# A change to a kernel

A Trainium2 kernel in Tile for eight cores. Each change is traced through the code before it is run; then its result is given, and at the end why.

## The inputs

From the reference program:

~~~python
D_MODEL = 1024
BATCH = 1
SEQ = 512
DEPTH = 1
DEC_BATCH = 1
DEC_SEQ = 256
PAST_LEN = 128
GRID_W = 64
EPS = 1e-6
POOL_WIDTH = D_MODEL // 2
POOL_WINDOWS = (2, 4, 8, 16)
POOL_GROUPS = len(POOL_WINDOWS)
POOL_GROUP_DIM = POOL_WIDTH // POOL_GROUPS
HEAD_DIM = 64
N_Q_HEADS = 8
N_KV_HEADS = 2
GQA_GROUP = N_Q_HEADS // N_KV_HEADS
ATTN_WIDTH = N_Q_HEADS * HEAD_DIM
KV_WIDTH = N_KV_HEADS * HEAD_DIM
MIX_WIDTH = POOL_WIDTH + ATTN_WIDTH
IN_WIDTH = POOL_WIDTH + ATTN_WIDTH + 2 * KV_WIDTH
ROPE_HALF = HEAD_DIM // 2
ROPE_THETA = 10000.0
ATTN_SCALE = 1.0 / math.sqrt(HEAD_DIM)
Q_BLOCK = 128
PEER_HEADS = 8
PEER_NKEYS = 128
PEER_EXPERTS = PEER_NKEYS * PEER_NKEYS
PEER_KEY_DIM = 256
PEER_HALF = PEER_KEY_DIM // 2
PEER_TOPK = 16
PEER_CHUNK = 128
kernel_name = "hymba_pool_gqa_peer_encoder"
_drawn_inputs = setup_float32
def setup_float32(seed: int = 0) -> dict:
    key = jax.random.key(0)
    ks = jax.random.split(key, 15)
    f32 = jnp.float32
    nrm = lambda k, shape, s: jax.random.normal(k, shape, f32) * s
    return {
        "x_prompt": nrm(ks[0], (BATCH, SEQ, D_MODEL), 1.0),
        "x_sample": nrm(ks[1], (DEC_BATCH, DEC_SEQ, D_MODEL), 1.0),
        "norm1_g": 1.0 + nrm(ks[2], (DEPTH, D_MODEL), 0.02),
        "w_in": nrm(ks[3], (DEPTH, D_MODEL, IN_WIDTH), D_MODEL ** -0.5),
        "pool_w": nrm(ks[4], (DEPTH, POOL_GROUPS, POOL_GROUP_DIM, POOL_GROUP_DIM), POOL_GROUP_DIM ** -0.5),
        "pool_scale": 1.0 + nrm(ks[5], (DEPTH, POOL_WIDTH), 0.02),
        "q_norm_g": 1.0 + nrm(ks[6], (DEPTH, HEAD_DIM), 0.02),
        "k_norm_g": 1.0 + nrm(ks[7], (DEPTH, HEAD_DIM), 0.02),
        "w_out": nrm(ks[8], (DEPTH, MIX_WIDTH, D_MODEL), MIX_WIDTH ** -0.5),
        "norm2_g": 1.0 + nrm(ks[9], (DEPTH, D_MODEL), 0.02),
        "peer_wq": nrm(ks[10], (DEPTH, D_MODEL, PEER_HEADS * PEER_KEY_DIM), D_MODEL ** -0.5),
        "peer_subkeys": nrm(ks[11], (DEPTH, PEER_HEADS, 2, PEER_NKEYS, PEER_HALF), PEER_HALF ** -0.5),
        "peer_u": nrm(ks[12], (DEPTH, PEER_EXPERTS, D_MODEL), D_MODEL ** -0.5),
        "peer_v": nrm(ks[13], (DEPTH, PEER_EXPERTS, D_MODEL), PEER_HEADS ** -0.5),
    }
def setup_float32(seed=0):
    import zlib
    import numpy as np
    out = dict(_drawn_inputs(seed))
    spreads = {}
    factors = {'norm1_g': 2.779, 'pool_scale': 8.216, 'q_norm_g': 8.0, 'k_norm_g': 8.0, 'norm2_g': 21.362}
    for name, (base, spread) in spreads.items():
        noise = np.random.default_rng([zlib.crc32(name.encode()), seed]).standard_normal(out[name].shape)
        drawn = base * np.exp(spread * noise) if base else spread * noise
        out[name] = __import__('jax').numpy.asarray(drawn.astype(out[name].dtype))
    for name, factor in factors.items():
        out[name] = (out[name] * factor).astype(out[name].dtype)
    return out
def setup_inputs():
    return {k: jnp.asarray(v).astype(jnp.bfloat16) for k, v in setup_float32(0).items()}
~~~

## The kernel

This version passes the check below. Parts that the changes do not touch are left out, as marked.

~~~python
import numpy as np
from concourse import mybir, bass
F32 = mybir.dt.float32
F16 = mybir.dt.float16
BF16 = mybir.dt.bfloat16
I32 = mybir.dt.int32
ALU = mybir.AluOpType
ACTF = mybir.ActivationFunctionType
AX = mybir.AxisListType
GROUPS = [list(range(8))]
NC = 8
PP, SS = 64, 32
T = PP + SS
EPS = 1e-6
WINDOWS = (2, 4, 8, 16)
STAIR = ((0, 1, 16), (1, 2, 8), (2, 4, 5), (4, 8, 3), (8, 16, 1))
NCAND = sum((a1 - a0) * n for a0, a1, n in STAIR)
def input_shard_spec():
    chip = ("core_a", "core_b", "hbm")
    return {
        "peer_wq": (None, None, chip),
        "peer_subkeys": (None, chip, None, None, None),
# ... lines 23 to 33 stand in the diff
        sin = np.concatenate([-np.sin(ar), np.sin(ar), -np.sin(ac), np.sin(ac)], 1)
        tab[c] = np.concatenate([cos, sin], 1)
    return tab
def band_tables():
    tab = np.zeros((NC, 128, 4, T), np.float32)
# ... lines 39 to 45 stand in the diff
                if start + own + i < n:
# ... lines 47 to 53 stand in the diff
                    tab[c, base_row + i, g, col0 + i] -= 1.0
    return tab.astype(np.float16)
def bc(ap, shape, axis):
    return ap.unsqueeze(axis).to_broadcast(shape)
def kernel(tc, ins, outs):
    nc = tc.nc
    v, s, g, pe, sp = nc.vector, nc.scalar, nc.gpsimd, nc.tensor, nc.sync
    rope_d = nc.inline_tensor(rope_tables(), name="rope_tab")
    band_d = nc.inline_tensor(band_tables(), name="band_tab")
    id16_d = nc.inline_tensor(np.eye(128, dtype=np.float16), name="id16_tab")
    xp, xs_in = ins["x_prompt"], ins["x_sample"]
# ... lines 65 to 67 left out
    with ExitStack() as es:
        cp = es.enter_context(tc.sbuf_pool(name="const", bufs=1))
        big = es.enter_context(tc.sbuf_pool(name="big", bufs=1))
        pa = es.enter_context(tc.psum_pool(name="psA", bufs=2))
        pb = es.enter_context(tc.psum_pool(name="psB", bufs=4))
        kvP_all = big.tile([128, 2, NC, PP], F16, name="kvP_all")
        kvS_all = big.tile([128, 2, NC, SS], F16, name="kvS_all")
        xnP_all = big.tile([128, NC, 8, PP], F16, name="xnP_all")
        xnS_all = big.tile([128, NC, 8, SS], F16, name="xnS_all")
        sel = big.tile([128, 3, T], F16, name="sel")
        G_all = [big.tile([128, NC, 256], F16, name=f"G_all{j}") for j in range(6)]
        rcv = [big.tile([128, NC, 128], F16, name=f"rcv{j}") for j in range(6)]
        xnP_f, xnS_f = (t[:].rearrange("p r k t -> p (r k t)").bitcast(BF16) for t in (xnP_all, xnS_all))
# ... lines 81 to 105 stand in the diff
        for i in range(4):
            sp.dma_start(out=wA[:, 2 * i:2 * i + 2, 512:1024], in_=wi_r[:, 2 * i:2 * i + 2, 512:1024])
        for i in range(2):
            sp.dma_start(out=wA[:, 4 * i:4 * i + 4, 0:512], in_=wi_r[:, 4 * i:4 * i + 4, 0:512])
        qkg = cp.tile([T, 2, 64], BF16, name="qkg")
        def load_g(i, nm, n):
            g.dma_start(out=grow[i][0:n, :], in_=ins[nm][0, :].rearrange("(k p) -> k p", p=128))
        load_g(0, "norm1_g", 8)
# ... lines 114 to 125 stand in the diff
        load_g(1, "norm2_g", 8)
        pw = cp.tile([128, 4, 128], BF16, name="pw")
        g.dma_start(out=pw[:], in_=pool_w[0].rearrange("g i o -> i g o"))
        u_r = u[0].rearrange("(a p) d -> p a d", p=128)
        uR = []
        for j in range(6):
            f = G_all[j][:].rearrange("p r f -> p (r f)").bitcast(BF16)
            uR += [f[:, 0:1024], f[:, 1024:2048]]
        uR += [rcv[j][:].rearrange("p r f -> p (r f)").bitcast(BF16) for j in range(4)]
        def load_u(eng, i):
            if i < 6:
                f = G_all[i][:].rearrange("p r f -> p (r f)").bitcast(BF16).rearrange("p (a d) -> p a d", a=2)
                eng.dma_start(out=f, in_=u_r[:, 2 * i:2 * i + 2, :])
            else:
                for a in (2 * i, 2 * i + 1):
                    eng.dma_start(out=uR[a], in_=u_r[:, a, :])
        wB = big.tile([128, 8, 1024], BF16, name="wB", tag="wB")
# ... lines 143 to 145 left out
        eps = cp.tile([128, 1], F32, name="eps")
        v.memset(eps[:], EPS)
        ln64 = cp.tile([128, 1], F32, name="ln64")
        v.memset(ln64[:], -4.1588830833596715)
        ones = cp.tile([128, 128], BF16, name="ones")
        v.memset(ones[:], 1.0)
        idb = cp.tile([128, 128], BF16, name="idb")
        idf = cp.tile([128, 128], F32, name="idf")
        iota8 = cp.tile([128, 128, 8], F16, name="iota8")
        iotai = cp.tile([128, 4, 128], I32, name="iotai")
        uT = [big.tile([128, 8, 128], BF16, name=f"uT{a}") for a in range(16)]
        skT = big.tile([128, 2, 128], BF16, name="skT")
        half = [0]
        def fill(eng, n=1):
            for _ in range(n):
                a, h = divmod(half[0], 2)
                if a == 16:
                    return
                pt = pb.tile([128, 4, 128], BF16, name="ptu", tag="b")
                for k in range(4):
# ... lines 166 to 171 stand in the diff
        kvT = [cp.tile([128, 2, n], F16, name=f"kvT{n}") for n in (PP, SS)]
        with tc.sbuf_pool(name="mixer", bufs=1) as mp:
            v.tensor_copy(idb[:], id16)
            def gain(i, n):
                pg = pb.tile([128, n], BF16, name="pg", tag="b")
                pe.transpose(pg[:], grow[i][0:n, :], idb[0:n, 0:n])
                gT = cp.tile([128, n], F32, name=f"gT{i}")
                v.tensor_copy(gT[:], pg[:])
                return gT[:]
            g1 = gain(0, 8)
            hT = []
            for i in (0, 1):
                xT = pb.tile([128, 4, T], F32, name="xT", tag="b")
                for k in range(4):
                    pe.matmul(xT[:, k, :], x[0:T, (4 * i + k) * 128:(4 * i + k + 1) * 128], id16[0:T, 0:T], start=True, stop=True)
                h = mp.tile([128, 4, 128], F16, name=f"hT{i}")
                v.tensor_tensor(h[:, :, 0:T], xT[:], bc(g1[:, 4 * i:4 * i + 4], [128, 4, T], 2), ALU.mult)
                hT.append(h)
            junk = mp.tile([128, 1024], BF16, name="junk")
            ss1 = mp.tile([T, 1], F32, name="ss1")
            s.activation(junk[0:T, :], x[0:T, :], ACTF.Square, accum_out=ss1[:])
            L1 = mp.tile([T, 1], F32, name="L1")
            s.activation(L1[:], ss1[:], ACTF.Ln, scale=1.0 / 1024, bias=eps[0:T, :])
            rsq = mp.tile([T, 1], F32, name="rsq")
            s.activation(rsq[:], L1[:], ACTF.Exp, scale=-1.0, bias=ln64[0:T, :])
            rs1 = mp.tile([T, 1], F32, name="rs1")
            s.activation(rs1[:], L1[:], ACTF.Exp, scale=-0.5)
            lrs = mp.tile([T, 1], F32, name="lrs")
            v.tensor_scalar(lrs[:], L1[:], -0.5, None, ALU.mult)
            tabs = [mp.tile([T, 2, 64], F32, name=f"tabs{i}") for i in (0, 1)]
            def make_tabs(i, sc):
                v.scalar_tensor_tensor(tabs[i][:, 0, :], rope[:, 0:64], sc, qkg[:, i, :], ALU.mult, ALU.mult)
                for b in (0, 1):
                    f = lambda ap, bb: ap.rearrange("p (c b f) -> p c b f", c=2, b=2)[:, :, bb, :]
                    v.scalar_tensor_tensor(f(tabs[i][:, 1, :], b), f(rope[:, 64:128], b), sc, f(qkg[:, i, :], 1 - b),
# ... lines 207 to 215 stand in the diff
                for b in (0, 1):
                    f = lambda ap, bb: ap.rearrange("p (h c b f) -> p h c b f", c=2, b=2, f=16)[:, :, :, bb, :]
                    sn = f(tabs[ti][:, 1, :], b).to_broadcast([T, nh, 2, 16])
                    v.tensor_tensor(f(t2[:].rearrange("p h d -> p (h d)"), b), f(z, 1 - b), sn, ALU.mult)
                if between:
                    between()
                v.tensor_tensor(t1[:], z.rearrange("p (h d) -> p h d", d=64),
                                bc(tabs[ti][:, 0, :], [T, nh, 64], 1), ALU.mult)
                v.tensor_tensor(t1[:], t1[:], t2[:], ALU.add)
                return t1
            def head_scale(ss, nh, nm):
                rr = mp.tile([T, nh], F32, name="rr" + nm)
                s.activation(rr[:], ss, ACTF.Ln, scale=rsq[:], bias=eps[0:T, :])
                s.activation(rr[:], rr[:], ACTF.Exp, scale=-0.5, bias=lrs[:])
                return rr
            kv16 = mp.tile([T, 2, 128], F16, name="kv16")
# ... lines 232 to 239 stand in the diff
            ptk = pb.tile([128, 2, T], F16, name="ptk", tag="b")
            for k in range(8):
                if k == 6:
                    for i in (0, 1):
                        pe.transpose(ptk[:, i, :], kv16[:, i, :], id16[0:T, 0:T])
# ... lines 245 to 254 stand in the diff
            wait_kv = [send(dst[:], kt[:], repeat="R p c t -> S p c R t") for dst, kt in zip((kvP_all, kvS_all), kvT)]
            load_u(sp, 0)
            for i in range(2):
                sp.dma_start(out=wB[:, 4 * i:4 * i + 4, :], in_=wo_r[:, 4 * i:4 * i + 4, :])
            sp.dma_start(out=wqt[:], in_=wq[0].rearrange("(k p) n -> p k n", p=128))
            sp.dma_start(out=skR[:], in_=sk[0, 0].rearrange("p k e -> k p e"))
            for i in (1, 2, 3, 4):
# ... lines 262 to 270 stand in the diff
            q16 = [mp.tile([T, 2, 2, 64], F16, name=f"q16{hh}") for hh in (0, 1)]
# ... lines 272 to 308 stand in the diff
                for kv in (0, 1):
                    r = slice(kv * 64, kv * 64 + 64)
                    ps = pa.tile([128, 512], F32, name="sp2", tag=f"a{kv}")
# ... lines 312 to 318 stand in the diff
            nm = [mp.tile([128, 1], F32, name=f"nm{i}") for i in range(6)]
            l = [mp.tile([128, 1], F32, name=f"l{i}") for i in range(6)]
            dg = [mp.tile([128, 128], F16, name=f"dg{i}") for i in range(6)]
            def smax(i):
                v.tensor_reduce(nm[i][:], S[i], AX.X, ALU.max, negate=True)
                s.activation(p[i][:], S[i], ACTF.Exp, bias=nm[i][:], accum_out=l[i][:])
            def diag(i):
                v.reciprocal(l[i][:], l[i][:])
                v.tensor_scalar(dg[i][:], id16, l[i][:], None, ALU.mult)
            pps = [None] * 6
            def transp(i):
                pps[i] = pb.tile([128, nblk[i], 128], F32, name="ptp", tag="b")
                for b in range(nblk[i]):
# ... lines 332 to 347 stand in the diff
                pe.matmul(ps[:], qTs[r].rearrange("p h t -> p (h t)"),
# ... lines 349 to 383 stand in the diff
                    pe.matmul(ops[:, 2 * kv + j].rearrange("p h t -> p (h t)"), V2[:, b, kv].rearrange("p r d -> p (r d)"),
                              PT[i][:, b, :], start=b == 0, stop=b == 3)
            mixA = mp.tile([128, 4, T], F16, name="mixA")
            for h in (0, 1):
                r = slice(h * 64, h * 64 + 64)
                (s.copy if h else v.tensor_copy)(mixA[r, :, 0:PP], ops[r, :, h, :])
            ops2 = pb.tile([128, 2, 2, 2, 32], F32, name="ops2", tag="b")
            for kv in (0, 1):
                for b in range(2):
                    pe.matmul(ops2[:, kv].rearrange("p a h t -> p (a h t)"), V2[:, 4 + b, kv].rearrange("p r d -> p (r d)"),
                              PT[4 + kv][:, b, :], start=b == 0, stop=b == 1)
            for h in (0, 1):
# ... lines 396 to 404 stand in the diff
            for dh in (0, 1):
                for db in range(4):
                    for k in range(4):
                        pe.matmul(x1T[dh][:, db, 0:T], wB[:, 4 + k, (4 * dh + db) * 128:(4 * dh + db + 1) * 128], mixA[:, k, :],
                                  start=False, stop=k == 3 and db == 3)
                s.activation(sqx[dh][:], x1T[dh][:, :, 0:T], ACTF.Square)
                v.tensor_tensor(xg[dh][:], x1T[dh][:, :, 0:T], bc(g2[:, 4 * dh:4 * dh + 4], [128, 4, T], 2), ALU.mult)
            for db in range(8):
                pe.matmul(ss2[:], ones[:], sqx[db // 4][:, db % 4, :], start=db == 0, stop=db == 7)
            rs2 = mp.tile([128, T], F32, name="rs2")
            s.activation(rs2[:], ss2[:], ACTF.Ln, scale=1.0 / 1024, bias=eps[:])
            s.activation(rs2[:], rs2[:], ACTF.Exp, scale=-0.5)
            for dst, t0, t1 in ((xnTS, PP, T), (xnTP, 0, PP)):
                for dh in (0, 1):
                    v.tensor_tensor(dst[:, 4 * dh:4 * dh + 4, :], xg[dh][:, :, t0:t1], bc(rs2[:, t0:t1], [128, 4, t1 - t0], 1), ALU.mult)
                if t0:
                    wait_S = send(xnS_all[:], xnTS[:], repeat="R p k t -> S p R k t")
                else:
                    wait_P = send(xnP_all[:], xnTP[:], repeat="R p k t -> S p R k t")
            for i in (0, 1):
                s.copy(x1s[:, :, 4 * i:4 * i + 4].rearrange("p t b -> p b t"), x1T[i][:, :, 0:T])
        v.memset(uR[10][0:1, 0:1], 0.0)
        for i in range(5, 8):
            load_u(sp, i)
        v_r = vv[0].rearrange("(a p) d -> p a d", p=128)
        vA = big.tile([128, 10, 1024], BF16, name="vA", tag="wA")
        for i in range(2):
            sp.dma_start(out=vA[:, 5 * i:5 * i + 5, :], in_=v_r[:, 5 * i:5 * i + 5, :])
        vB = big.tile([128, 6, 1024], BF16, name="vB", tag="wB")
        sp.dma_start(out=vB[:], in_=v_r[:, 10:16, :])
        def vblk(a):
            return vA[:, a, :] if a < 10 else vB[:, a - 10, :]
        for i in range(8):
            fill(s if i % 2 else v)
        pts = pb.tile([128, 2, 128], BF16, name="skp", tag="b")
        for i in range(2):
# ... lines 441 to 446 stand in the diff
        def head_q(dst, src, n):
            for hf in (0, 1):
                ps = pb.tile([128, n], F32, name="qps", tag="b")
                for k in range(8):
                    pe.matmul(ps[:], wqt[:, k, hf * 128:(hf + 1) * 128], src[:, :, k, :], start=k == 0, stop=k == 7)
                (v.tensor_copy if hf else s.copy)(dst[:, hf, :], ps[:])
        sE = rp.tile([128, 6, 2, 128], I32, name="sE")
        sv = rp.tile([128, 6, 2, 16], F32, name="sv")
        def top(tl, src):
            ps = pb.tile([128, 2, 2, 128], F32, name="sps", tag="b")
            for jj, t in enumerate(tl):
                for hf in (0, 1):
                    pe.matmul(ps[:, jj, hf, :], src[:, hf, (t % 4) * 128:(t % 4) * 128 + 128], skT[:, hf, :], start=True, stop=True)
            v.scalar_tensor_tensor(sE[:, tl[0]:tl[0] + 2].rearrange("p a c b -> p (a c b)"),
                                   ps[:].bitcast(I32).rearrange("p a c b -> p (a c b)"), -128,
                                   iotai[:].rearrange("p a b -> p (a b)"), ALU.bitwise_and, ALU.bitwise_or)
            rows = [(sE[:, t, hf, :].bitcast(F32), sv[:, t, hf, :]) for t in tl for hf in (0, 1)]
            tmp = [rp.tile([128, 128], F32, name="tmp", tag="tmp", bufs=4) for _ in rows]
# ... lines 465 to 468 left out
            for (row, o), t in zip(rows, tmp):
                v.max(out=o[:, 8:16], in_=t[:])
        wait_S()
        head_q(qT2[1], xnS_all, 256)
        fill(s, 2)
        top((4, 5), qT2[1])
        wait_P()
# ... lines 476 to 482 stand in the diff
            v.tensor_scalar(c1[:], svi[:, :, 0, :], 127, 7, ALU.bitwise_and, ALU.logical_shift_left)
            v.tensor_scalar(c2[:], svi[:, :, 1, :], 127, None, ALU.bitwise_and)
            mx = rp.tile([128, 6, 1], F32, name="mx")
            v.tensor_scalar(mx[:], sv[:, :, 0, 0:1], 1.0 / 64, None, ALU.add)
            d1 = rp.tile([128, 6, 16], F32, name="d1")
            d2 = rp.tile([128, 6, 16], F32, name="d2")
            v.tensor_tensor(d1[:], sv[:, :, 0, :], mx[:].to_broadcast([128, 6, 16]), ALU.subtract)
            v.tensor_tensor(d2[:], sv[:, :, 1, :], sv[:, :, 1, 0:1].to_broadcast([128, 6, 16]), ALU.subtract)
            cand = rp.tile([128, 6, NCAND], F32, name="cand")
            code = rp.tile([128, 6, NCAND], I32, name="code")
            off = 0
            for a0, a1, nb in STAIR:
                na = a1 - a0
                shp = [128, 6, na, nb]
                for dst, p1, p2, op in ((cand, d1, d2, ALU.add), (code, c1, c2, ALU.bitwise_or)):
                    v.tensor_tensor(dst[:, :, off:off + na * nb].rearrange("p h (a b) -> p h a b", a=na),
                                    p1[:, :, a0:a1].unsqueeze(3).to_broadcast(shp),
                                    p2[:, :, 0:nb].unsqueeze(2).to_broadcast(shp), op)
                off += na * nb
            v.scalar_tensor_tensor(cand[:].bitcast(I32).rearrange("p a b -> p (a b)"),
                                   cand[:].bitcast(I32).rearrange("p a b -> p (a b)"), -16384,
                                   code[:].rearrange("p a b -> p (a b)"), ALU.bitwise_and, ALU.bitwise_or)
            cv = rp.tile([128, 6, 16], F32, name="cv")
            rest = rp.tile([128, 6, NCAND], F32, name="rest")
            for h in range(6):
                v.max(out=cv[:, h, 0:8], in_=cand[:, h, :])
            for h in range(6):
                v.match_replace(out=rest[:, h, :], in_to_replace=cv[:, h, 0:8], in_values=cand[:, h, :], imm_value=-3.0e38)
            for h in range(6):
                v.max(out=cv[:, h, 8:16], in_=rest[:, h, :])
# ... lines 513 to 518 stand in the diff
            v.reciprocal(cw[:], cw[:])
            v.scalar_tensor_tensor(cw[:].rearrange("p a b -> p (a b)"), th[:].rearrange("p a b -> p (a b)"), 1.0,
                                   cw[:].rearrange("p a b -> p (a b)"), ALU.add, ALU.mult)
            ii = rp.tile([128, 2, 6, 16], I32, name="ii")
            v.tensor_scalar(ii[:, 0], cvi, 7, 127, ALU.logical_shift_right, ALU.bitwise_and)
            v.tensor_scalar(ii[:, 1], cvi, 127, None, ALU.bitwise_and)
            sel_t = rp.tile([128, 6, 3, 16], F16, name="sel_t")
            v.tensor_copy(sel_t[:, :, 0:2, :].rearrange("p h i k -> p i h k"), ii[:])
            zs = rp.tile([128, 6, 1], F32, name="zs")
# ... lines 528 to 533 stand in the diff
            selT = rp.tile([48, NC, T], F16, name="selT")
            v.tensor_copy(selT[:, :, 0:PP], pts[:, 0:4, :].rearrange("p a (b t) -> p (a b) t", b=2))
            v.tensor_copy(selT[:, :, PP:T], pts[:, 4:6, :].rearrange("p a (b t) -> p (a b) t", b=4))
            return send(sel[:], selT[:].rearrange("p s t -> p (s t)"), rearrange="R (i k) (S t) -> S (R k) i t", sizes={"i": 3})
        gp = es.enter_context(tc.sbuf_pool(name="gates", bufs=2))
        x1g = cp.tile([128, 6, 128], F32, name="x1g")
        waits = [None] * 6
        def gate_batches():
            for j in range(6):
                gs = big.tile([128, 128, 16], F16, name="gs", tag="uraw", bufs=3)
                for hf in (0, 1):
                    t0 = 16 * j + 8 * hf
                    oo = (rp, big)[hf].tile([128, 2, 128, 8], F16, name="oo", tag=("sE", "wqt")[hf])
                    o1, o2 = oo[:, 0], oo[:, 1]
                    shp = [128, 128, 8]
                    v.tensor_tensor(o2, iota8[:], bc(sel[:, 1, t0:t0 + 8], shp, 1), ALU.is_equal)
                    v.tensor_tensor(o1, iota8[:], bc(sel[:, 0, t0:t0 + 8], shp, 1), ALU.is_equal)
                    v.tensor_tensor(o1, o1, bc(sel[:, 2, t0:t0 + 8], shp, 1), ALU.mult)
                    for q in (0, 1):
                        ps = pb.tile([128, 4, 128], F32, name="gps", tag="b")
                        for i in range(4):
                            pe.matmul(ps[:, i, :], o2[:, :, 4 * q + i], o1[:, :, 4 * q + i], start=True, stop=True)
                        t1 = 8 * hf + 4 * q
                        s.copy(gs[:, :, t1:t1 + 4].rearrange("p i t -> p t i"), ps[:])
                        if (hf, q) == (1, 1):
# ... lines 559 to 583 stand in the diff
                        pe.transpose(ps[:, j, :], x1s[:, 16 * (3 * jj + j):16 * (3 * jj + j) + 16, :].rearrange("p t b -> p (t b)"), idf[:])
                    s.copy(x1g[:, 3 * jj:3 * jj + 3, :], ps[:])
        def product(j):
            waits[j]()
            at = big.tile([128, 16, NC, 16], F16, name="at", tag="uraw", bufs=3)
            o = 16 * j if j < 4 else 16 * (j - 4)
            hv = hidg[:, :, 0:512] if j < 4 else hidg[:, :, 512:768]
            hv = hv.rearrange("p a (r t) -> p a r t", r=NC)[:, :, :, o:o + 16]
            gv = G_all[j][:].rearrange("p r (a t) -> p a r t", a=16)
            v.tensor_tensor(at[:], hv, gv, ALU.mult)
            return at
        def finish(j):
            rwaits[j]()
            sm = gp.tile([128, 128], F32, name="sm", tag="sm")
# ... lines 598 to 631 stand in the diff
~~~

## The check

Each version is built for the chip and then run in the instruction-level simulator with its race detector on. The run must end, and the outputs must be finite and agree with the reference within bounds. A version can fail by a data race, a semaphore race, a deadlock, NaN or inf, wrong values, a read of memory that it has not written, or a refusal by the build. The simulator fills memory that was never written with NaN and refuses most reads of bytes that still belong to an earlier tile. Tile gives a tile its slot at its first write; tiles of one tag take their slots in the order in which the code first writes them, while other ready work may be reordered; a deadlock over slots is found when the kernel is built.

## Change 1, to the kernel above

~~~diff
--- before.py
+++ after.py
@@ -23,11 +23,12 @@
         "peer_u": (None, chip, None),
         "peer_v": (None, chip, None),
     }
+SORD = np.concatenate([np.arange(0, SS, 2), np.arange(1, SS, 2)])
 def rope_tables():
     inv = 1.0 / (10000.0 ** (np.arange(0, 32, 2, dtype=np.float32) / 32))
     tab = np.zeros((NC, T, 128), np.float32)
     for c in range(NC):
-        pos = np.concatenate([PP * c + np.arange(PP), SS * c + np.arange(SS)])
+        pos = np.concatenate([PP * c + np.arange(PP), SS * c + SORD])
         row, col = (pos // 64).astype(np.float32), (pos % 64).astype(np.float32)
         ar, ac = row[:, None] * inv, col[:, None] * inv
         cos = np.concatenate([np.cos(ar), np.cos(ar), np.cos(ac), np.cos(ac)], 1)
@@ -39,7 +40,8 @@
     for c in range(NC):
         for n, own, base_row, halo_row, col0 in ((512, PP, 0, T, 0), (256, SS, PP, T + 16, PP)):
             start = own * c
-            where = {start + i: base_row + i for i in range(own)}
+            order = np.arange(own) if own == PP else SORD
+            where = {start + int(t): base_row + i for i, t in enumerate(order)}
             for i in range(8):
                 if start - 8 + i >= 0:
                     where[start - 8 + i] = halo_row + i
@@ -47,7 +49,7 @@
                     where[start + own + i] = halo_row + 8 + i
             for g, w in enumerate(WINDOWS):
                 for i in range(own):
-                    t = start + i
+                    t = start + int(order[i])
                     lo, hi = max(t - w // 2, 0), min(t + w - w // 2, n)
                     for s in range(lo, hi):
                         tab[c, where[s], g, col0 + i] += 1.0 / (hi - lo)
@@ -81,25 +83,33 @@
         fin_all = [(xnP_f if j < 4 else xnS_f)[:, 1024 * (j % 4):1024 * (j % 4) + 1024].rearrange("p (r c) -> p r c", r=NC)
                    for j in range(6)]
         shared = [kvP_all, kvS_all, xnP_all, xnS_all, sel] + G_all + rcv
-        cc = es.enter_context(tc.collective(replica_groups=GROUPS, sems=5 + 18, shared_outs=[t[:] for t in shared]))
+        cc = es.enter_context(tc.collective(replica_groups=GROUPS, sems=5 + 20, shared_outs=[t[:] for t in shared]))
         es.enter_context(tc.manual_schedule())
         sems = iter(cc.sems)
         def send(dst_ap, src_ap, **pat):
             sem = next(sems)
             n = cc.remote_dma_broadcast_einops(dst_ap, src_ap, remote_sem=sem, **pat)
             return lambda: cc.wait_inc(sem, n, acquire=[dst_ap])
+        s.preload_act_table_set("natural_log_exp_and_others")
         id16t = cp.tile([128, 128], F16, name="id16t")
         s.dma_start(out=id16t[:], in_=id16_d[:])
         id16 = id16t[:]
         pid = s.partition_id()
         rope = cp.tile([T, 128], F32, name="rope")
         s.dma_start(out=rope[:], in_=rope_d[bass.ds(pid, 1), :, :].rearrange("o p f -> (o p) f"))
-        s.preload_act_table_set("natural_log_exp_and_others")
+        left, right = (pid + 7) % 8, (pid + 1) % 8
+        xh = cp.tile([32, 1024], BF16, name="xh")
+        s.dma_start(out=xh[0:8, :], in_=xp[0, bass.ds(left * PP + PP - 8, 8), :])
+        s.dma_start(out=xh[8:16, :], in_=xp[0, bass.ds(right * PP, 8), :])
+        s.dma_start(out=xh[16:24, :], in_=xs_in[0, bass.ds(left * SS + SS - 8, 8), :])
+        s.dma_start(out=xh[24:32, :], in_=xs_in[0, bass.ds(right * SS, 8), :])
         grow = [cp.tile([8, 128], BF16, name=f"grow{i}") for i in range(3)]
         x = cp.tile([128, 1024], BF16, name="x")
         pid = sp.partition_id()
         sp.dma_start(out=x[0:PP, :], in_=xp[0, bass.ds(pid * PP, PP), :])
-        sp.dma_start(out=x[PP:T, :], in_=xs_in[0, bass.ds(pid * SS, SS), :])
+        for e in (0, 1):
+            sp.dma_start(out=x[PP + 16 * e:PP + 16 * e + 16, :],
+                         in_=xs_in[0].rearrange("(n e) d -> n e d", e=2)[bass.ds(pid * 16, 16), e, :])
         wA = big.tile([128, 8, 1280], BF16, name="wA", tag="wA")
         wi_r = w_in[0].rearrange("(k p) n -> p k n", p=128)
         sp.dma_start(out=wA[:, :, 1024:1280], in_=wi_r[:, :, 1024:1280])
@@ -114,12 +124,6 @@
         g.dma_start(out=qkg[:, 1, :], in_=ins["k_norm_g"][0, :].partition_broadcast(T))
         g.dma_start(out=qkg[:, 0, :], in_=ins["q_norm_g"][0, :].partition_broadcast(T))
         pid = g.partition_id()
-        left, right = (pid + 7) % 8, (pid + 1) % 8
-        xh = cp.tile([32, 1024], BF16, name="xh")
-        g.dma_start(out=xh[0:8, :], in_=xp[0, bass.ds(left * PP + PP - 8, 8), :])
-        g.dma_start(out=xh[8:16, :], in_=xp[0, bass.ds(right * PP, 8), :])
-        g.dma_start(out=xh[16:24, :], in_=xs_in[0, bass.ds(left * SS + SS - 8, 8), :])
-        g.dma_start(out=xh[24:32, :], in_=xs_in[0, bass.ds(right * SS, 8), :])
         band = cp.tile([128, 4, T], F16, name="band")
         g.dma_start(out=band[:], in_=band_d[bass.ds(pid, 1), :, :, :].rearrange("o p w f -> (o p) w f"))
         load_g(2, "pool_scale", 4)
@@ -166,6 +170,13 @@
                     pe.transpose(pt[:, k, :], uR[a][:, (4 * h + k) * 128:(4 * h + k + 1) * 128], idb[:])
                 (s.copy if eng is s else v.tensor_copy)(uT[a][:, 4 * h:4 * h + 4], pt[:])
                 half[0] += 1
+        wsrc = cp.tile([128, 512], BF16, name="wsrc")
+        v.memset(wsrc[:], 0.0)
+        def warm(n):
+            pt = pb.tile([128, 512], F32, name="warm", tag="b")
+            for _ in range(n):
+                pe.matmul(pt[:], wsrc[:, 0:128], wsrc[:], start=True, stop=True)
+        warm(8)
         x1s = cp.tile([128, T, 8], F32, name="x1s")
         xnTP = cp.tile([128, 8, PP], F16, name="xnTP")
         xnTS = cp.tile([128, 8, SS], F16, name="xnTS")
@@ -207,9 +218,18 @@
                                            ALU.mult, ALU.mult)
             make_tabs(1, 1.0)
             make_tabs(0, 0.125)
+            xhT = pb.tile([128, 8, 32], F32, name="xhT", tag="b")
+            for k in range(8):
+                pe.matmul(xhT[:, k, :], xh[:, k * 128:(k + 1) * 128], id16[0:32, 0:32], start=True, stop=True)
             zK = pb.tile([T, 256], F32, name="zK", tag="b")
             for k in range(8):
                 pe.matmul(zK[:], hT[k // 4][:, k % 4, 0:T], wA[:, k, 1024:1280], start=k == 0, stop=k == 7)
+            for i in (0, 1):
+                v.tensor_tensor(hT[i][:, :, T:128], xhT[:, 4 * i:4 * i + 4], bc(g1[:, 4 * i:4 * i + 4], [128, 4, 32], 2), ALU.mult)
+            ssh = mp.tile([128, 1], F32, name="ssh")
+            rs0 = mp.tile([128, 1], F32, name="rs0")
+            s.copy(rs0[0:T, :], rs1[:])
+            s.activation(junk[T:128, :], xh[:], ACTF.Square, accum_out=ssh[T:128, :])
             def rope_parts(z, nh, ti, nm, between=None):
                 t1 = mp.tile([T, nh, 64], F32, name="t1" + nm)
                 t2 = mp.tile([T, nh, 64], F32, name="t2" + nm)
@@ -232,8 +252,10 @@
             ssk = mp.tile([T, 2], F32, name="ssk")
             for h in (0, 1):
                 s.activation(junk[0:T, 0:64], zK[:, 64 * h:64 * h + 64], ACTF.Square, accum_out=ssk[:, h:h + 1])
+            s.activation(kv16[:, 1, :], zK[:, 128:256], ACTF.Copy, scale=rs1[:])
             rrk = head_scale(ssk[:], 2, "k")
-            s.activation(kv16[:, 1, :], zK[:, 128:256], ACTF.Copy, scale=rs1[:])
+            s.activation(rs0[T:128, :], ssh[T:128, :], ACTF.Ln, scale=1.0 / 1024, bias=eps[T:128, :])
+            s.activation(rs0[T:128, :], rs0[T:128, :], ACTF.Exp, scale=-0.5)
             tk = rope_parts(zK[:, 0:128], 2, 1, "k")
             v.tensor_tensor(kv16[:, 0, :].rearrange("p (h d) -> p h d", h=2), tk[:], bc(rrk[:], [T, 2, 64], 2), ALU.mult)
             zQ = [pb.tile([T, 256], F32, name=f"zQ{hh}", tag="b") for hh in (0, 1)]
@@ -245,10 +267,6 @@
                 rhs = wA[:, k, 512:1024].rearrange("p (k hh n) -> p hh k n", k=2, hh=2)
                 for hh in (0, 1):
                     pe.matmul(zQ[hh][:], hT[k // 4][:, k % 4, 0:T], rhs[:, hh], start=k == 0, stop=k == 7)
-            ssh = mp.tile([128, 1], F32, name="ssh")
-            rs0 = mp.tile([128, 1], F32, name="rs0")
-            s.copy(rs0[0:T, :], rs1[:])
-            s.activation(junk[T:128, :], xh[:], ACTF.Square, accum_out=ssh[T:128, :])
             v.tensor_copy(kvT[0][:], ptk[:, :, 0:PP])
             v.tensor_copy(kvT[1][:], ptk[:, :, PP:T])
             v.memset(uR[0][0:1, 0:1], 0.0)
@@ -262,9 +280,7 @@
                 load_u(sp, i)
             g.iota(iotai[:], pattern=[[0, 4], [1, 128]], base=0, channel_multiplier=0)
             g.iota(iota8[:], pattern=[[1, 128], [0, 8]], base=0, channel_multiplier=0, allow_small_or_imprecise_dtypes=True)
-            xhT = pb.tile([128, 8, 32], F32, name="xhT", tag="b")
-            for k in range(8):
-                pe.matmul(xhT[:, k, :], xh[:, k * 128:(k + 1) * 128], id16[0:32, 0:32], start=True, stop=True)
+            warm(2)
             qTp = [mp.tile([128, 2, PP], F16, name=f"qTp{hh}") for hh in (0, 1)]
             qTs = mp.tile([128, 4, SS], F16, name="qTs")
             ssq = [mp.tile([T, 4], F32, name=f"ssq{hh}") for hh in (0, 1)]
@@ -272,37 +288,37 @@
             sqq = [mp.tile([T, 4, 64], F32, name=f"sqq{hh}") for hh in (0, 1)]
             for hh in (0, 1):
                 s.activation(sqq[hh][:], zQ[hh][:].rearrange("p (h d) -> p h d", d=64), ACTF.Square)
+            zP = pb.tile([128, 512], F32, name="zP", tag="b")
             for k in range(8):
-                s.activation(hT[k // 4][:, k % 4, T:128], xhT[:, k, :], ACTF.Copy, scale=g1[:, k:k + 1])
-            s.activation(rs0[T:128, :], ssh[T:128, :], ACTF.Ln, scale=1.0 / 1024, bias=eps[T:128, :])
-            s.activation(rs0[T:128, :], rs0[T:128, :], ACTF.Exp, scale=-0.5)
-            zP = pb.tile([128, 512], F32, name="zP", tag="b")
-            def pool_z(k0, k1):
-                for k in range(k0, k1):
-                    pe.matmul(zP[:], hT[k // 4][:, k % 4, :], wA[:, k, 0:512], start=k == 0, stop=k == 7)
-            pool_z(0, 3)
-            ptv = pb.tile([128, 6, 128], F16, name="ptv", tag="b")
+                pe.matmul(zP[:], hT[k // 4][:, k % 4, :], wA[:, k, 0:512], start=k == 0, stop=k == 7)
+            ptv = pa.tile([128, 6, 128], F16, name="ptv", tag="a0")
             V2 = mp.tile([128, 6, 2, 2, 64], F16, name="V2")
             ptv_r = ptv[:].rearrange("p b (k d) -> p b k d", k=2)
+            for w in wait_kv:
+                w()
             for hh in (0, 1):
                 tq = rope_parts(zQ[hh][:], 4, 0, f"q{hh}", lambda: v.tensor_reduce(ssq[hh][:], sqq[hh][:], AX.X, ALU.add))
                 rrq = head_scale(ssq[hh][:], 4, f"q{hh}")
+                if hh == 0:
+                    for b in range(4):
+                        pe.transpose(ptv[:, b, :], kvP_all[:, 1, 2 * b:2 * b + 2, :].rearrange("p r t -> p (r t)"), id16)
+                    for b in range(2):
+                        pe.transpose(ptv[:, 4 + b, :], kvS_all[:, 1, 4 * b:4 * b + 4, :].rearrange("p r t -> p (r t)"), id16)
                 v.tensor_tensor(q16[hh][:].rearrange("p j k d -> p k j d"), tq[:].rearrange("p (k j) d -> p k j d", k=2),
                                 bc(rrq[:].rearrange("p (k j) -> p k j", k=2), [T, 2, 2, 64], 3), ALU.mult)
+            zp16 = mp.tile([128, 512], F16, name="zp16")
             for hh in (0, 1):
                 ptq = pb.tile([128, 2, T], F16, name="ptq", tag="b")
                 for j in range(2):
                     pe.transpose(ptq[:, j, :], q16[hh][:, j].rearrange("p k d -> p (k d)"), id16[0:T, 0:T])
-                v.tensor_copy(qTp[hh][:], ptq[:, :, 0:PP])
-                (s.copy if hh else v.tensor_copy)(qTs[:, 2 * hh:2 * hh + 2, :], ptq[:, :, PP:T])
+                eng = v.tensor_copy if hh else s.copy
+                eng(qTp[hh][:], ptq[:, :, 0:PP])
+                eng(qTs[:, 2 * hh:2 * hh + 2, :], ptq[:, :, PP:T])
                 if hh == 0:
-                    for w in wait_kv:
-                        w()
-                    for b in range(4):
-                        pe.transpose(ptv[:, b, :], kvP_all[:, 1, 2 * b:2 * b + 2, :].rearrange("p r t -> p (r t)"), id16)
-                    for b in range(2):
-                        pe.transpose(ptv[:, 4 + b, :], kvS_all[:, 1, 4 * b:4 * b + 4, :].rearrange("p r t -> p (r t)"), id16)
+                    s.activation(zp16[:], zP[:], ACTF.Copy, scale=rs0[:])
                     s.copy(V2[:, :, :, 0, :], ptv_r)
+                    s.copy(V2[:, :, :, 1, :], ptv_r)
+                    warm(2)
             g2, psc = gain(1, 8), gain(2, 4)
             S = [None] * 4
             for j in (0, 1):
@@ -312,7 +328,9 @@
                     pe.matmul(ps[:], qTp[j][r].rearrange("p h t -> p (h t)"),
                               kvP_all[r, 0].rearrange("p r t -> p (r t)"), start=True, stop=True)
                     S[2 * j + kv] = ps[:]
-            pool_z(3, 8)
+            dps = pb.tile([128, 4, T], F32, name="dps", tag="b")
+            for w in range(4):
+                pe.matmul(dps[:, w, :], zp16[:, w * 128:(w + 1) * 128], band[:, w, :], start=True, stop=True)
             nblk = [4, 4, 4, 4, 2, 2]
             p = [mp.tile([128, 128 * n], F16, name=f"p{i}") for i, n in enumerate(nblk)]
             PT = [mp.tile([128, n, 128], F16, name=f"PT{i}") for i, n in enumerate(nblk)]
@@ -332,16 +350,20 @@
                     pe.matmul(pps[i][:, b, :], p[i][:, b * 128:(b + 1) * 128], dg[i][:], start=True, stop=True)
             def evac(i, eng):
                 (s.copy if eng is s else v.tensor_copy)(PT[i][:], pps[i][:])
+            def early(k0, k1):
+                for db in range(8):
+                    for k in range(k0, k1):
+                        pe.matmul(x1T[db // 4][:, db % 4, 0:T], wB[:, k, db * 128:(db + 1) * 128], mixP[:, k, :], start=False, stop=False)
             smax(0)
             smax(1)
             smax(2)
             diag(0)
             transp(0)
             smax(3)
+            dT = mp.tile([128, 4, T], F16, name="dT")
+            s.copy(dT[:], dps[:])
             diag(1)
             transp(1)
-            zp16 = mp.tile([128, 512], F16, name="zp16")
-            s.activation(zp16[:], zP[:], ACTF.Copy, scale=rs0[:])
             for kv in (0, 1):
                 r = slice(kv * 64, kv * 64 + 64)
                 ps = pa.tile([128, 256], F32, name="sp3", tag=f"a{kv}")
@@ -349,35 +371,31 @@
                           kvS_all[r, 0].rearrange("p r t -> p (r t)"), start=True, stop=True)
                 S.append(ps[:])
             evac(0, v)
+            yps = pb.tile([128, 4, T], F32, name="yps", tag="b")
+            for w in range(4):
+                pe.matmul(yps[:, w, :], pw[:, w, :], dT[:, w, :], start=True, stop=True)
             smax(4)
             diag(2)
             transp(2)
             evac(1, s)
             smax(5)
-            dps = pb.tile([128, 4, T], F32, name="dps", tag="b")
-            for w in range(4):
-                pe.matmul(dps[:, w, :], zp16[:, w * 128:(w + 1) * 128], band[:, w, :], start=True, stop=True)
-            dT = mp.tile([128, 4, T], F16, name="dT")
-            s.copy(dT[:], dps[:])
+            mixP = mp.tile([128, 4, T], F16, name="mixP")
+            v.tensor_tensor(mixP[:], yps[:], bc(psc, [128, 4, T], 2), ALU.mult)
+            x1T = [pa.tile([128, 4, 128], F32, name=f"x1T{i}", tag=f"a{i}") for i in (0, 1)]
+            for db in range(8):
+                pe.matmul(x1T[db // 4][:, db % 4, 0:T], x[0:T, db * 128:(db + 1) * 128], id16[0:T, 0:T], start=db % 4 == 0, stop=False)
             diag(3)
             transp(3)
             evac(2, v)
-            yps = pb.tile([128, 4, T], F32, name="yps", tag="b")
-            for w in range(4):
-                pe.matmul(yps[:, w, :], pw[:, w, :], dT[:, w, :], start=True, stop=True)
             diag(4)
             evac(3, s)
-            v.tensor_copy(V2[:, :, :, 1, :], ptv_r)
             transp(4)
-            mixP = mp.tile([128, 4, T], F16, name="mixP")
-            v.tensor_tensor(mixP[:], yps[:], bc(psc, [128, 4, T], 2), ALU.mult)
+            early(0, 2)
             diag(5)
             transp(5)
-            evac(4, s)
-            evac(5, v)
-            x1T = [pa.tile([128, 4, 128], F32, name=f"x1T{i}", tag=f"a{i}") for i in (0, 1)]
-            for db in range(8):
-                pe.matmul(x1T[db // 4][:, db % 4, 0:T], x[0:T, db * 128:(db + 1) * 128], id16[0:T, 0:T], start=db % 4 == 0, stop=False)
+            evac(4, v)
+            evac(5, s)
+            early(2, 4)
             ops = pb.tile([128, 4, 2, 64], F32, name="ops", tag="b")
             for i, (j, kv) in enumerate(((0, 0), (0, 1), (1, 0), (1, 1))):
                 for b in range(4):
@@ -396,9 +414,6 @@
                 r = slice(h * 64, h * 64 + 64)
                 (s.copy if h else v.tensor_copy)(
                     mixA[r, :, PP:T].rearrange("p (k a) t -> p k a t", k=2), ops2[r, :, :, h, :])
-            for db in range(8):
-                for k in range(4):
-                    pe.matmul(x1T[db // 4][:, db % 4, 0:T], wB[:, k, db * 128:(db + 1) * 128], mixP[:, k, :], start=False, stop=False)
             sqx = [mp.tile([128, 4, T], BF16, name=f"sqx{i}") for i in (0, 1)]
             xg = [mp.tile([128, 4, T], F32, name=f"xg{i}") for i in (0, 1)]
             ss2 = pb.tile([128, T], F32, name="ss2", tag="b")
@@ -441,6 +456,10 @@
             pe.transpose(pts[:, i, :], skR[:, i, :], idb[:])
         v.tensor_copy(skT[:], pts[:])
         v.tensor_copy(idf[:], id16)
+        ownsum = cp.tile([128, 16], F16, name="ownsum")
+        ownf = cp.tile([128, 16], F32, name="ownf")
+        v.tensor_reduce(ownf[:], id16.rearrange("p (r q) -> p q r", r=NC), AX.X, ALU.add)
+        v.tensor_copy(ownsum[:], ownf[:])
         rp = es.enter_context(tc.sbuf_pool(name="route", bufs=1))
         hidg = rp.tile([128, 16, 768], F16, name="hidg")
         qT2 = [rp.tile([128, 2, n * NC], F16, name=f"qT2{n}") for n in (PP, SS)]
@@ -476,7 +495,7 @@
         head_q(qT2[0], xnP_all, 512)
         top((0, 1), qT2[0])
         top((2, 3), qT2[0])
-        def route():
+        def route_a():
             svi = sv[:].bitcast(I32)
             c1 = rp.tile([128, 6, 16], I32, name="c1")
             c2 = rp.tile([128, 6, 16], I32, name="c2")
@@ -513,6 +532,9 @@
             cvi = cv[:].bitcast(I32)
             cw = rp.tile([128, 6, 16], F32, name="cw")
             v.tensor_scalar(cw[:].bitcast(I32), cvi, -16384, 8192, ALU.bitwise_and, ALU.bitwise_or)
+            return cv, cw
+        def route_b(cv, cw):
+            cvi = cv[:].bitcast(I32)
             th = rp.tile([128, 6, 16], F32, name="th")
             s.activation(th[:], cw[:], ACTF.Tanh, scale=0.5)
             v.tensor_scalar(cw[:], th[:], -1.0, 1.0, ALU.mult, ALU.add)
@@ -528,6 +550,8 @@
             v.tensor_reduce(zs[:], cw[:], AX.X, ALU.add)
             v.reciprocal(zs[:], zs[:])
             v.tensor_tensor(sel_t[:, :, 2, :], cw[:], zs[:].to_broadcast([128, 6, 16]), ALU.mult)
+            return sel_t
+        def route_c(sel_t):
             pts = pb.tile([48, 6, 128], F16, name="pts", tag="b")
             for i in range(6):
                 pe.transpose(pts[:, i, :], sel_t[:, i].rearrange("p i k -> p (i k)"), id16)
@@ -559,25 +583,29 @@
                             waits[j] = send(G_all[j][:], gs[:].rearrange("p i t -> p (i t)"), rearrange="R p (S e) -> S p R e")
                         yield
         gb = gate_batches()
-        G0 = 7
+        cands = route_a()
         for a in range(16):
             ps = pa.tile([128, 512], F32, name="hps", tag="a0")
             for k in range(8):
                 pe.matmul(ps[:], uT[a][:, k, :], xnP_all[:, :, k, :], start=k == 0, stop=k == 7)
             s.activation(hidg[:, a, 0:512], ps[:], ACTF.Gelu)
-            if a >= G0:
+            if a == 3:
+                sel_t = route_b(*cands)
+            elif a == 4:
+                route_c(sel_t)()
+            elif a >= 6:
                 next(gb)
-            fill(s)
+            fill(s, 2)
             ps = pa.tile([128, 256], F32, name="hps", tag="a1")
             for k in range(8):
                 pe.matmul(ps[:], uT[a][:, k, :], xnS_all[:, :, k, :], start=k == 0, stop=k == 7)
             s.activation(hidg[:, a, 512:768], ps[:], ACTF.Gelu)
-            if a >= G0:
+            if a >= 6:
                 next(gb)
-            fill(s)
-            if a == G0 - 2:
-                route()()
-            if a == 3:
+            if a >= 12:
+                next(gb)
+            fill(s, 2)
+            if a == 2:
                 for jj in (0, 1):
                     ps = pb.tile([128, 3, 128], F32, name="xgp", tag="b")
                     for j in range(3):
@@ -598,34 +626,59 @@
             v.tensor_reduce(sm[:], rcv[j][:].rearrange("p r c -> p c r"), AX.X, ALU.add)
             fin = gp.tile([128, 128], BF16, name="fin", tag="fin")
             v.tensor_tensor(fin[:], sm[:], x1g[:, j, :], ALU.add)
+            if j == 4:
+                return send(fin_all[j], fin[:], repeat="R (q b) c -> S (R q) b c", sizes={"b": 8})
             return send(fin_all[j], fin[:], repeat="R p c -> S p R c")
         def store(j, w):
             w()
-            o = outs[0][0] if j < 4 else outs[1][0]
-            m = 16 * j if j < 4 else 16 * (j - 4)
-            o = o.rearrange("(r m) (b c) -> m b r c", r=NC, b=8)[m:m + 16]
-            sp.dma_start(out=o.rearrange("m b r c -> (m b) r c"), in_=fin_all[j])
+            if j < 4:
+                o = outs[0][0].rearrange("(r m) (b c) -> m b r c", r=NC, b=8)[16 * j:16 * j + 16]
+                sp.dma_start(out=o.rearrange("m b r c -> (m b) r c"), in_=fin_all[j])
+            else:
+                o = outs[1][0].rearrange("(n e) c -> n e c", e=2)[:, j - 4, :]
+                sp.dma_start(out=o, in_=fin_all[j].rearrange("p r c -> p (r c)"))
         rwaits = [None] * 6
+        rcv5 = rcv[5][:].rearrange("p r c -> p (r c)").rearrange("p (h c) -> p h c", h=2)
+        fin5 = fin_all[5].rearrange("p r c -> p (r c)").rearrange("p (h c) -> p h c", h=2)
+        lw, pfs = [], []
         at = product(0)
         pend = None
         for j in range(6):
             stage = big.tile([128, 1024], F16, name="stage", tag=f"uT{j}")
-            nxt = product(j + 1) if 0 < j < 5 else None
+            nxt = product(j + 1) if j < 5 else None
             for h in (0, 1):
                 ps = pa.tile([128, 512], F32, name="opsum", tag=f"a{h}")
                 for a in range(16):
                     pe.matmul(ps[:], at[:, a].rearrange("p r t -> p (r t)"),
                               vblk(a)[:, h * 512:(h + 1) * 512], start=a == 0, stop=a == 15)
-                    if j == 0 and a % 4 == 3:
-                        next(gb, None)
                 if h == 0 and j:
                     if pend:
                         store(*pend)
                     pend = (j - 1, finish(j - 1))
-                (v.tensor_copy if h else s.copy)(stage[:, h * 512:(h + 1) * 512], ps[:])
-            if j == 0:
-                nxt = product(1)
+                if j < 5:
+                    (v.tensor_copy if h else s.copy)(stage[:, h * 512:(h + 1) * 512], ps[:])
+                    continue
+                c = slice(h * 512, h * 512 + 512)
+                s.copy(stage[:, h * 512:h * 512 + 256], ps[:, 0:256])
+                v.tensor_copy(stage[:, h * 512 + 256:h * 512 + 512], ps[:, 256:512])
+                lw.append(send(rcv5[:, h], stage[:, c], rearrange="R (S q) c -> S (R q) c"))
+                pf = pb.tile([16, 512], F32, name="pf", tag="b")
+                for i in range(4):
+                    pe.matmul(pf[:, i * 128:(i + 1) * 128], x1s[:, 80:96, 4 * h + i], idf[:], start=i == 0, stop=False)
+                pfs.append(pf)
             at = nxt
-            rwaits[j] = send(rcv[j][:], stage[:], rearrange="R (S q) (b c) -> S (q b) R c", sizes={"b": 8})
+            if j < 5:
+                rwaits[j] = send(rcv[j][:], stage[:], rearrange="R (S q) (b c) -> S (q b) R c", sizes={"b": 8})
         store(*pend)
-        store(5, finish(5))
+        for h in (0, 1):
+            lw[h]()
+            pf = pfs[h]
+            pe.matmul(pf[:], ownsum[:], rcv5[:, h], start=False, stop=True)
+            fl = gp.tile([16, 512], BF16, name="fl", tag="fl")
+            s.copy(fl[:, 0:256], pf[:, 0:256])
+            v.tensor_copy(fl[:, 256:512], pf[:, 256:512])
+            lw[h] = send(fin5[:, h], fl[:], repeat="R q c -> S (R q) c")
+        for h in (0, 1):
+            lw[h]()
+            o = outs[1][0].rearrange("(n e) c -> n e c", e=2)[:, 1, h * 512:h * 512 + 512]
+            sp.dma_start(out=o, in_=fin5[:, h])
~~~

### Trace

1. Hunks in order.
 - `SORD`, the rope positions and the band rows put a core's 32 sample tokens even-first.
 - Semaphores go from 5+18 to 5+20. The `xh` loads move from the g queue to the s queue. `x[PP:T]` is loaded as two 16-row strided DMAs.
 - `wsrc` and `warm` are new (pb tag "b").
 - `xhT`, the halo part of `hT`, `ssh` and `rs0` move earlier. `zP` becomes one run of eight matmuls. `ptv` moves to pa tag "a0", and the `wait_kv` waits move up.
 - `dps`, `dT`, `yps`, `mixP`, `x1T` and `early` are reordered.
 - `ownsum` and `ownf` are new. `route` splits in three. Gate batches start at a = 6, with fills of two.
 - The tail: j = 4 has a new layout, and j = 5 is finished by matmul in `pf` with `fl` and half sends.

2. Token order. `x` row PP+16e+n receives token 2(16·pid+n)+e, which is 32·pid+2n+e. `SORD` at index 16e+n is 2n+e, so x and the rope positions agree. In the band, `where[start + int(t)]` = base_row+i with t = `order[i]`, and the centre term subtracts at `base_row + i, col0 + i`, the same token. Halo rows 112 to 127 remain in natural order, like `xh[16:32]`. Keys and values share one order, so attention is unaffected.

3. Halo path. `left` and `right` now come from `s.partition_id()` and are used only on s; g still reads its own pid for `band`. `xhT` [128,8,32] F32 is 1 KiB, one bank. Each matmul there is a complete start/stop, so later starts clear only bits. The v multiply takes one PSUM input and `g1` from SBUF. `rs1`, `junk` and `eps` are written before the moved s lines. `rs0` is complete before `zp16`.

4. Does tag "b" (4 bufs) lock up? First-write order is warm, pg, xT0, xT1, xhT, zK, zQ0, zQ1, ptk, warm, zP.
 - xhT needs the first warm tile, whose only accessor is PE. zK needs pg copied. The zQ tiles need xT multiplied. ptk needs xhT, whose v multiplies sit ahead of the kvT copies.
 - The second warm needs zK, read by s and by rope on v. Even if zP had to wait for zQ0, its v and s readers need neither zP nor any later PE work.
 - Then ptq0, warm, ptq1, pg, pg, dps, pps0, pps1, yps, pps2. pps2 reuses dps, read by `s.copy(dT...)`, which yps already needed. pps3 takes pps0 after `evac(0, v)`; pps4 takes pps1 after `evac(1, s)`; pps5 takes yps after mixP.
 Every releaser precedes its waiter, so no cycle forms.

5. pa tags. a0 order: ptv, S0, S2, S4, x1T0. S2 waits for ptv, read by two s copies that follow `zp16`; `zp16` reads only zP and rs0. S4 waits for S0's exp, x1T0 for S2's exp. a1: S1, S3, S5, x1T1; x1T1 waits for `smax(3)`, issued long before. The `wait_kv` waits follow the kv sends, whose sources are `kvT`.

6. `early` reads `mixP` and `x1T`, both written before `early(0, 2)`. k runs 0–1, then 2–3, all with start=False; the x matmuls start each bank at db%4 == 0. The closing matmuls come later. The sums are unchanged.

7. Routing. `route_a` returns cv and cw, `route_b` rebuilds `cvi`, and `route_c` gets `sel_t`. Sel is waited for at a = 4, and the first gate batch runs at a = 6. Yields: 6·2·2 = 24. Calls: a = 6..15 gives 10+10, a = 12..15 adds 4, total 24. The 24th call sends batch 5 before yielding, so `waits[5]` is set and no StopIteration arises.

8. Could an incoming gate overwrite `uR` in `G_all`? Printed fills before the loop: 8+2 = 10 halves; a = 0..3 adds 16, giving 26. uR[0..11] needs 24. The `pts` transposes of `route_c` sit behind these on PE, in program order. A peer's gates wait for all sel data, hence for these reads. uR[12..15] lie in `rcv`, filled by stages only after the up projection. Closed.

9. Slots of "uraw" (3): gs0..gs5, at0, at1. at1 is now made before the j = 0 matmuls; it needs gs4's send, already issued. at3 needs at0, read at j = 0, and is made at j = 2. No cycle.

10. j = 4: `fin` partition is (q b), sent to (R q), b, c. Row 16R+q is even token 2(16R+q), and the store takes e = 0. Correct.

11. j = 5: stage partition is (S q); rcv5 partition becomes (R q). `ownf[p,q]` sums id16 over r, so it is 1 where p%16 = q; the matmul sums over R. The residual `x1s[:, 80:96, 4h+i]` times `idf` gives odd tokens, columns (4h+i)·128. The i = 0 start clears the bank; i = 1..3 find clear bits and overwrite; the last matmul adds on all 512 columns, the rule the Trainium skill gives for PSUM accumulation. `x1s` and `idf` are both F32; `ownsum` and `rcv5` both F16.

12. s and v both read one bank in `ps` and `pf`. The Trainium skill's PSUM page calls even two reads a collision; Tile orders same-bank accesses of two engines within a tensor, so the copies serialise. `fin5` overlies xnS_all, but a peer sends only after every core's half stage, behind its up projection on PE.

13. Semaphores: kv 2, xn 2, sel 1, G 6, rcv 5, fin 5, lw 2, final 2 = 25 = 5+20.

14. Space per partition in the late phase, in bytes. big: kv 3072, xn 12288, sel 576, G 24576, rcv 12288, wA 20480, wB 16384, uT 32768, skT 512, uraw 12288, with wqt 4096 and skR 512 inferred from their loads: 139840. const with wsrc 1024, ownsum 32 and ownf 64: about 22144. route with hidg 24576: about 46128. gates with fl 2048: 3584. Total about 211696 against about 208 KiB usable by the Trainium skill's SBUF page. It fits by about 1.1 KB, though tiles in unprinted lines could change it.

15. Forecast: no fault found. The riskiest new access is the `pf` accumulation over `rcv5`; `lw[h]()` before the matmul and `start=i == 0` close it. The narrow space margin is the remaining doubt. The version should pass.

Verdict before the run: it passes the check (chance of passing: 82 in 100).

### Result

The version passed the check.

## Why change 1 passed

A near version failed with a data race:

~~~text
concourse.bass_interp.WorkerRaceCondition: Worker process crashed during simulation: 1 (exit code 1), 2 (exit code 1), 3 (exit code 1), 4 (exit code 1), 5 (exit code 1), 7 (exit code 1), 8 (exit code 1)
Worker 1 raised bass_rust.RaceCondition: Multi-core race on G_all4_115: prior op issued by core 0, current op issued by core 5 (detected on core 0)
WRITE(G_all4_115) without proper synchronization with prior op READ(G_all4_115) which is core 0 PE instruction #821, but this WRITE is only synchronized with core 0 PE instructions through #816.
[cut]
~~~

From that version to this one:

~~~diff
--- before.py
+++ after.py
@@ -596,5 +596,5 @@
             elif a >= 6:
                 next(gb)
-            fill(s)
+            fill(s, 2)
             ps = pa.tile([128, 256], F32, name="hps", tag="a1")
             for k in range(8):
@@ -605,5 +605,5 @@
             if a >= 12:
                 next(gb)
-            fill(s)
+            fill(s, 2)
             if a == 2:
                 for jj in (0, 1):
~~~

The tightest place is the reuse of `G_all` as storage for the `peer_u` blocks. `fill` transposes half a block of `uR[a]` on PE. A peer may push gates into the same bytes once it holds `sel` from every core. This core's own `sel` send depends on the `pts` transposes in `route_c`, and the peer's gate reads of `sel` wait for its count, so a peer's write is ordered after this core's PE work up to those transposes and no further. The detector's message shows such a bound, PE through #816, without saying which instruction #816 is.

The printed fills before the loop make 8 + 2 = 10 halves. With `fill(s, 2)` twice per trip, a = 0..3 adds 16. All 24 halves of `uR[0]` to `uR[11]`, the blocks held in the six `G_all` buffers, are therefore read before `route_c(sel_t)()` at a == 4.

The near version has `fill(s)` in both places: 10 + 8 = 18 halves. Halves 18 and 19, both of `uR[9]`, come after `pts`. `uR[9]` is the second half of `G_all[4]`, the buffer that the message names: core 5 writes it, synchronised with core 0's PE only through #816, while the read is #821. The message does not print #821, but in the printed code only the transposes of `fill` read `G_all` on PE.

Blocks 12 to 15 lie in `rcv`, written only after the read of `G_all` in a peer's `product` has waited for every core's gates. This core sends its first gates at a == 7, after all 32 halves have been read.

On a chip. No chip run of this version is shown, and a pass in the simulator leaves that open.

The trace in hindsight. The forecast was right. Step 8 decided it: its count of 10 + 16 = 26 halves against 24 needed holds, and so does the chain from `pts` through `sel` to the peer's gate write. The near version breaks exactly that count. One reason in step 8 falls short: that `rcv` is filled "only after the up projection" holds for the sender's up projection, which does not order this core's reads of `uR[12]` to `uR[15]`; the wait for this core's gates does. 

Step 14 rested on sizes inferred for `wqt` and `skR`, whose allocations are left out, and on a total called "about". With the three `NCAND` tiles padded to 32 bytes the sum is 211744, still under about 212,800. The pass settles the space doubt, since the build accepted it. Step 8 also rested on printed fills only.

To carry over. When a buffer is reused as a remote receive target, count the local reads issued before the event that the senders wait for, and recount whenever that event moves earlier in a loop.
